# A change to a kernel

A Trainium2 kernel in raw Bass. Each change is traced through the code before it is run; then its result is given, and at the end why.

## The inputs

From the reference program:

~~~python
D_MODEL = 2048
BATCH = 1
SEQ = 256
DEPTH = 2
N_A = DEPTH // 2
N_B = DEPTH - N_A
DA_HEADS = 8
DA_HEAD_DIM = 128
DA_ROT = DA_HEAD_DIM // 4
DA_QKV = 3 * DA_HEADS * 2 * DA_HEAD_DIM
MLA_HEADS = 16
Q_LORA = 384
KV_LORA = 512
QK_NOPE = 128
QK_ROPE = 64
V_DIM = 128
D_FF = 4 * D_MODEL
ROPE_THETA = 500000.0
Q_BLOCK = 128
NORM_EPS = 1e-6
SUBLN_EPS = 1e-5
kernel_name = "yoco_diffattn_mla_hybrid"
_drawn_inputs = setup_inputs
def setup_inputs(seed: int = 0) -> dict:
    key = jax.random.key(seed)
    ks = jax.random.split(key, 24)
    f32 = jnp.float32
    def w(k, shape, fan_in):
        return jax.random.normal(k, shape, f32) * (fan_in ** -0.5)
    def gain(k, shape):
        return 1.0 + 0.02 * jax.random.normal(k, shape, f32)
    return {
        "x": jax.random.normal(ks[0], (BATCH, SEQ, D_MODEL), f32),
        "positions": jnp.broadcast_to(jnp.arange(SEQ, dtype=jnp.int32), (BATCH, SEQ)),
        "a_norm_g": gain(ks[1], (N_A, D_MODEL)),
        "a_w_qkv": w(ks[2], (N_A, D_MODEL, DA_QKV), D_MODEL),
        "a_lambda": 0.1 * jax.random.normal(ks[3], (N_A, 4, DA_HEAD_DIM), f32),
        "a_subln_g": gain(ks[4], (N_A, 2 * DA_HEAD_DIM)),
        "a_w_o": w(ks[5], (N_A, DA_HEADS * 2 * DA_HEAD_DIM, D_MODEL), DA_HEADS * 2 * DA_HEAD_DIM),
        "kv_in_norm_g": gain(ks[6], (D_MODEL,)),
        "w_dkv": w(ks[7], (D_MODEL, KV_LORA + QK_ROPE), D_MODEL),
        "kv_norm_g": gain(ks[8], (KV_LORA,)),
        "w_ukv": w(ks[9], (KV_LORA, MLA_HEADS * (QK_NOPE + V_DIM)), KV_LORA),
        "b_norm_g": gain(ks[10], (N_B, D_MODEL)),
        "b_w_dq": w(ks[11], (N_B, D_MODEL, Q_LORA), D_MODEL),
        "b_q_norm_g": gain(ks[12], (N_B, Q_LORA)),
        "b_w_uq": w(ks[13], (N_B, Q_LORA, MLA_HEADS * (QK_NOPE + QK_ROPE)), Q_LORA),
        "b_w_o": w(ks[14], (N_B, MLA_HEADS * V_DIM, D_MODEL), MLA_HEADS * V_DIM),
        "mlp_norm_g": gain(ks[15], (DEPTH, D_MODEL)),
        "w_up": w(ks[16], (DEPTH, D_MODEL, D_FF), D_MODEL),
        "w_down": w(ks[17], (DEPTH, D_FF, D_MODEL), D_FF),
        "final_norm_g": gain(ks[18], (D_MODEL,)),
    }
def setup_inputs(seed=0):
    import zlib
    import numpy as np
    out = dict(_drawn_inputs(seed))
    spreads = {}
    factors = {'a_subln_g': 4.101,
     'kv_in_norm_g': 8.0,
     'kv_norm_g': 8.0,
     'b_norm_g': 8.0,
     'b_q_norm_g': 8.0,
     'mlp_norm_g': 2.714,
     'final_norm_g': 2.868}
    for name, (base, spread) in spreads.items():
        noise = np.random.default_rng([zlib.crc32(name.encode()), seed]).standard_normal(out[name].shape)
        drawn = base * np.exp(spread * noise) if base else spread * noise
        out[name] = __import__('jax').numpy.asarray(drawn.astype(out[name].dtype))
    for name, factor in factors.items():
        out[name] = (out[name] * factor).astype(out[name].dtype)
    return out
~~~

## The kernel

This version passes the check below. Parts that the changes do not touch are left out, as marked.

~~~python
from contextlib import ExitStack
import concourse.bass as bass
import numpy as np
from concourse import mybir
F32 = mybir.dt.float32
F32R = mybir.dt.float32r
I32 = mybir.dt.int32
ALU = mybir.AluOpType
ACT = mybir.ActivationFunctionType
AX = mybir.AxisListType
P = 128
SEQ, D = 256, 2048
TT = SEQ // P
KC = D // P
NB = 512
DFF = 4 * D
DA_HEADS, DA_DIM, DA_ROT = 8, 128, 32
# ... lines 18 to 24 left out
KEYS = P + 2 * P
DA_PAIRS = DA_HEADS // 2
QUARTERS = DFF // D
JB = D // NB
MLA_PAIRS = MLA_HEADS // 2
B_QKV = 0
B_WO = B_QKV + 3 * DA_PAIRS
B_MLP = [B_WO + JB, 0]
# ... lines 33 to 36 left out
B_MLP[1] = B_BWO + JB
B_END = B_MLP[1] + 2 * JB * QUARTERS
U_UP, U_QUARTER = JB, JB + JB // 2
# ... lines 40 to 45 left out
G_A, G_MLP, G_KVIN, G_B, G_KV, G_Q, G_SUB, G_END, G_PAD = 0, (16, 32), 48, 64, 80, 84, 87, 89, 96
V_INIT, V_WO, V_MLP0, V_BWO, V_MLP1 = 0, 4, 8, 12, 16
TWO_PI = 2 * np.pi
def twelve_bit_parts(value, n):
    parts = []
    for _ in range(n):
        e = np.floor(np.log2(abs(value))) - 11
        part = np.trunc(value / 2.0 ** e) * 2.0 ** e
# ... lines 54 to 60 left out
def gain_columns(inputs):
    columns = np.zeros((P, G_PAD), np.float32)
    gains = [inputs["a_norm_g"][0], *inputs["mlp_norm_g"], inputs["kv_in_norm_g"], inputs["b_norm_g"][0],
# ... lines 64 to 68 left out
def trunk(nc, x, positions, a_w_qkv, a_lambda, a_w_o, w_dkv, w_ukv, b_w_dq, b_w_uq, b_w_o, w_up, w_down,
# ... lines 70 to 77 left out
    out_tok = out[0].rearrange("(t p) n -> p t n", p=P)
    with ExitStack() as ctx:
        def sb(name, shape, dt=F32):
            return ctx.enter_context(nc.sbuf_tensor(name, shape, dt))
        def psum(name, shape):
            return ctx.enter_context(nc.psum_tensor(name, shape, F32))
        def sem(name):
            return ctx.enter_context(nc.semaphore(name))
        xs = sb("xs", [P, TT, D])
        opA = sb("opA", [P, KC, 2, SEQ], F32R)
        opB = sb("opB", [P, KC, 2, SEQ], F32R)
        raw = sb("raw", [P, 4, 4, NB])
        whi = sb("whi", [P, 8, NB], F32R)
        wlo = sb("wlo", [P, 8, NB], F32R)
        stage = sb("stage", [P, TT, NB])
        gains_kv_qk = sb("gains_kv_qk", [P, G_PAD + KC * SEQ])
        gains, kv_qk = gains_kv_qk[:, 0:G_END], gains_kv_qk[:, G_PAD:G_PAD + KC * SEQ]
        kv_sb = kv_qk[:, 0:2 * TT * NB].rearrange("p (a t n) -> p a t n", a=2, t=TT)
        qkT = kv_qk[:, 2 * TT * NB:KC * SEQ].rearrange("p (a n) -> p a n", a=2)
        xT = kv_qk.rearrange("p (c t) -> p c t", c=KC)
# ... lines 98 to 106 left out
        junk = sb("junk", [P, 2, NB])
        mask = sb("mask", [P, KEYS])
        ident = sb("ident", [P, P])
# ... lines 110 to 115 left out
        neg_half = sb("neg_half", [P, 4])
        ones = sb("ones", [P, 2])
        xss = sb("xss", [P, 5, TT, JB])
        xms = sb("xms", [P, 5, TT])
# ... lines 120 to 125 stand in the diff
        nmax = sb("nmax", [P, 4, TT])
        bias = sb("bias", [P, 4, TT])
        rowsum = sb("rowsum", [P, 4, TT])
        rinv = sb("rinv", [P, 4, TT])
        rneg = sb("rneg", [P, 4, TT])
        oss = sb("oss", [P, 4])
        oms = sb("oms", [P, 4])
        ors = sb("ors", [P, 4])
        qT = qkT[:, 0, :].rearrange("p (h t) -> p h t", h=4)
        kT = qkT[:, 1, :].rearrange("p (h t) -> p h t", h=4)
# ... lines 136 to 141 stand in the diff
        wlo_up = wlo[:].rearrange("p (s c) (a n) -> p s (c a) n", s=4, a=2)
        lam_rows = sq_sb[:, 0:4 * P].rearrange("p (a n) -> p a n", a=4)
        trig = prob[:, 0, :].rearrange("p (s w) -> p s w", s=2)[:, :, 0:TT * 48].rearrange(
            "p s (t f) -> p s t f", t=TT)
# ... lines 146 to 150 left out
        acc = [psum(f"acc{s}", [P, 2, NB]) for s in range(2)]
        side = [psum(f"side{i}", [P, NB]) for i in range(4)]
# ... lines 153 to 155 left out
        first_hi = sem("first_hi")
        first_lo = sem("first_lo")
        dq_ready = [sem(f"dq_ready{r}") for r in range(4)]
        x_in = sem("x_in")
        xT_in = [sem(f"xT_in{i}") for i in range(KC // 2)]
        small_in = sem("small_in")
# ... lines 162 to 167 stand in the diff
        lam_step = sem("lam_step")
        hi_ready = sem("hi_ready")
        lo_ready = sem("lo_ready")
        pe_halves = sem("pe_halves")
        bank0_done = sem("bank0_done")
        last_tile = sem("last_tile")
        drained = [sem(f"drained{s}") for s in range(2)]
        xT_done = sem("xT_done")
        xT_hi = sem("xT_hi")
        xT_lo = sem("xT_lo")
        xsq = sem("xsq")
        x_sums = sem("x_sums")
        xstat = sem("xstat")
        x_last = sem("x_last")
        rs_ready = sem("rs_ready")
# ... lines 183 to 212 left out
        ckv_ready = sem("ckv_ready")
        latT_done = sem("latT_done")
        latT_hi = sem("latT_hi")
        latT_lo = sem("latT_lo")
# ... lines 217 to 222 stand in the diff
        @block.sync
        def _(sp):
            def quad(b, r, src, first=False):
                if not first:
                    sp.wait_ge(lo_ready, 8 * b + 2 * r - 6)
                sp.dma_start(raw[:, r, 0:src.shape[1], 0:src.shape[2]], src).then_inc(raw_ready[r], 16)
# ... lines 229 to 231 left out
            def whole_up(b, w, col):
                for r in range(4):
                    sp.wait_ge(lo_ready, 8 * b + 2 * r - 6)
                    sp.dma_start(raw[:, r].rearrange("p c (a n) -> p (c a) n", a=2),
                                 w[:, 8 * (r % 2):8 * (r % 2) + 8, bass.ds(col + SEQ * (r // 2), SEQ)]).then_inc(raw_ready[r], 16)
            def qkv(p, first):
                if first:
                    def xT_pair(i):
                        cols = slice(G_PAD + 2 * SEQ * i if i else 0, G_PAD + 2 * SEQ * (i + 1))
                        sp.dma_start(gains_kv_qk[:, cols], gains_x[:, cols]).then_inc(xT_in[i], 16)
                    def first_rows(c0, c1, landed):
                        c = c0 % 4
                        sp.dma_start(raw[:, c0 // 4, c:c + c1 - c0, :], W_QKV[:, c0:c1, 0:NB]).then_inc(landed, 16)
# ... lines 245 to 257 left out
                    sp.dma_start(invf[:], freqs).then_inc(small_in, 16)
# ... lines 259 to 265 left out
            for j in range(JB):
                sp.dma_start(xs[:, :, NB * j:NB * j + NB], x_tok[:, :, NB * j:NB * j + NB]).then_inc(x_in, 16)
# ... lines 268 to 271 left out
            def mlp(l):
                with sp.Fori(0, QUARTERS) as q:
                    with sp.Fori(0, JB) as j:
                        whole_up(B_MLP[l] + 2 * JB * q + j, W_UP[l], D * q + NB * j)
                    with sp.Fori(0, JB) as j:
                        whole(B_MLP[l] + 2 * JB * q + JB + j, W_DOWN[l], NB * j, row=KC * q)
            mlp(0)
            whole(B_DKV, W_DKV, 0)
            for r in range(4):
                quad(B_RQ, r, W_DKV[:, 4 * r:4 * r + 4, KV_LORA:KV_LORA + ROPE])
                sp.dma_start(raw[:, r, :, ROPE:ROPE + Q_LORA], W_DQ[:, 4 * r:4 * r + 4, :]).then_inc(dq_ready[r], 16)
            with sp.Fori(0, MLA_PAIRS // 2) as g:
                for u in range(2):
                    quad(B_MLA + g, 2 * u, W_UKV[:, :, bass.ds(2 * NB * g + NB * u, NB)])
                    quad(B_MLA + g, 2 * u + 1, W_UQ[:, :, bass.ds(2 * Q_LORA * g + Q_LORA * u, Q_LORA)])
            with sp.Fori(0, JB) as j:
# ... lines 288 to 296 stand in the diff
            nc.gpsimd.memset(neg_half[:], -0.5).then_inc(const_ready, 1)
            nc.gpsimd.memset(ident[:], 0.0).then_inc(const_ready, 1)
            nc.gpsimd.memset(mask[:], 0.0).then_inc(const_ready, 1)
            nc.gpsimd.memset(ones[:], 1.0).then_inc(const_ready, 1)
            pool.wait_ge(const_ready, 4)
            nc.gpsimd.affine_select(out=ident[:], in_=ident[:], compare_op=ALU.not_equal, fill=1.0, base=0,
# ... lines 303 to 308 left out
            def stream_scale(t):
                pool.wait_ge(xstat, 2 * t + 2)
                nc.gpsimd.tensor_tensor(rs[:, t, :], xms2[:, t, :], neg_half[:, 0:TT], ALU.pow).then_inc(rs_ready, 1)
# ... lines 312 to 315 left out
            with pool.Fori(0, DA_PAIRS) as p:
                sub_norm(p)
            stream_scale(2)
            for k in range(2):
# ... lines 320 to 327 stand in the diff
            def wait_bank(s, uses, bank):
                if not (isinstance(uses, int) and uses == 0):
                    pe.wait_ge(drained[s], 2 * uses - 1 + bank)
            def half_tok(b, hf, s, op, n=NB, chunks=2, first=False, last=False, uses=0, urgent=False):
                pe.wait_ge(lo_ready, 8 * b + hf + 1)
                place = 2 * (hf % 4)
                order = [(c, t) for c in range(chunks) for t in range(TT)]
                if urgent and (first or last):
                    order = [(c, t) for t in range(TT) for c in range(chunks)]
                for c, t in order:
                    if first and c == 0:
                        wait_bank(s, uses, t)
                    a_hi, a_lo = (op[c][i][:, P * t:P * t + P] for i in range(2))
                    w_hi, w_lo = whi[:, place + c, 0:n], wlo[:, place + c, 0:n]
                    o = acc[s][:, t, 0:n]
                    mm(o, a_hi, w_hi, start=first and c == 0, stop=False)
                    mm(o, a_hi, w_lo, start=False, stop=False)
                    done = mm(o, a_lo, w_hi, start=False, stop=last and c == chunks - 1)
                    if urgent and last and t == 0 and c == chunks - 1:
                        done.then_inc(bank0_done, 1)
                done.then_inc(pe_halves, 1)
            def chunks_of(buf, c0, n=2):
                return [[buf[:, c0 + c, i, :] for i in range(2)] for c in range(n)]
            def block_tok(b, s, uses, buf, n=NB, ready=None, aside=None, urgent=False):
                for hf in range(8):
                    if ready:
                        ready(hf)
                    half_tok(b, hf, s, chunks_of(buf, 2 * hf), n, first=hf == 0, last=hf == 7, uses=uses,
                             urgent=urgent)
# ... lines 357 to 380 stand in the diff
                    pe.wait_ge(drained[s], 2 * uses)
                if v >= 2:
                    pe.wait_ge(xT_lo, 4 * (v - 1))
                j = v % JB
                for k in range(2):
                    bank = side[2 * (v % 2) + k]
                    for cc in range(2):
                        for t in range(TT):
                            col = NB * j + P * (2 * k + cc)
                            done = tr(bank[:, SEQ * cc + P * t:SEQ * cc + P * t + P], xs[:, t, col:col + P], ident[:])
                    done.then_inc(xT_done, 1)
            def x_sum_squares():
                pe.wait_ge(x_sums, 5)
                for t in range(TT):
                    done = mm(side[3][:, t:t + 1], sum_sb[:, P * t:P * t + P], ones[:, 0:1], start=True, stop=True)
# ... lines 396 to 404 stand in the diff
                    pe.wait_ge(xT_hi, c + 1)
                    if c % 2 == 0:
                        pe.wait_ge(first_hi, c // 2 + 1)
                    else:
                        pe.wait_ge(hi_ready, c // 2 + 1)
                    for t in range(TT):
                        mm(acc[0][:, t, :], opA[:, c, 0, halves[t]], whi[:, c, :], start=c == 0, stop=False)
                    if c % 2 == 0:
                        pe.wait_ge(first_lo, c // 2 + 1)
                    else:
                        pe.wait_ge(lo_ready, c // 2 + 1)
                    for t in range(TT):
                        mm(acc[0][:, t, :], opA[:, c, 0, halves[t]], wlo[:, c, :], start=False, stop=False)
                    pe.wait_ge(xT_lo, c + 1)
                    for t in range(TT):
                        done = mm(acc[0][:, t, :], opA[:, c, 1, halves[t]], whi[:, c, :], start=False, stop=False)
                    if c % 2:
                        done.then_inc(pe_halves, 1)
# ... lines 423 to 444 left out
            def da_values(p, v_drained, banks_read=None):
# ... lines 446 to 448 left out
                for h in range(2):
                    pe.wait_ge(attnT_ready, 2 * p + h + 1)
                    cols = slice(2 * DA_DIM * h, 2 * DA_DIM * (h + 1))
# ... lines 452 to 463 left out
            def opA_ready(first):
                return lambda hf: pe.wait_ge(xT_lo, 4 * (first + hf // 2) + 4)
            def qkv(p, first):
                b = B_QKV + 3 * p
                prev = None if first else p - 1
                if first:
                    first_chunks()
                    for hf in range(2, 8):
                        pe.wait_ge(xT_lo, 2 * hf + 2)
# ... lines 473 to 479 left out
                aside = {3: lambda: transpose_qk(2 * p + 1, 2), 5: lambda: da_scores(p, first)}
                if not first:
                    aside[1] = lambda: transpose_o(prev)
                block_tok(b + 2, 0, 2 * p + 1, opA, urgent=True, aside=aside)
# ... lines 484 to 486 left out
            last = DA_PAIRS - 1
            block_tok(B_WO, 1, U_WO[1], opB, ready=lambda hf: pe.wait_ge(opB_lo, 2 * hf + 2), aside={
                2: lambda: transpose_attn(2 * last, 2, 4 * last + 4),
                3: lambda: da_values(last, 4 * last + 4),
                4: lambda: transpose_o(last)})
            def out_proj(b0, uses, v0):
                for j in range(1, JB):
                    s, ps = (j + 1) % 2, j % 2
# ... lines 495 to 514 stand in the diff
                    return [u[s] + U_QUARTER * q + j for s in range(2)]
                def up(q):
                    with pe.Fori(0, JB) as j:
                        block_feat(B_MLP[l] + 2 * JB * q + j, up_uses(q, j))
                def hidden_ready(q):
                    return lambda hf: pe.wait_ge(hid_lo, 2 * JB * (QUARTERS * l + q) + hf + 1)
                for j in range(JB):
                    block_feat(B_MLP[l] + j, up_uses(0, j), ready=None if j else opA_ready(v_in), aside={} if j else {
                        0: lambda: transpose_x(v_in + JB - 1, 0, u[0])})
                with pe.Fori(0, QUARTERS - 1) as q:
                    with pe.Fori(0, JB // 2) as i:
                        for k in range(2):
                            block_tok(B_MLP[l] + 2 * JB * q + JB + 2 * i + k, 1 - k, u[1 - k] + U_QUARTER * q + U_UP + i, opB,
                                      ready=hidden_ready(q))
                    up(q + 1)
                q = QUARTERS - 1
# ... lines 531 to 537 stand in the diff
                        aside[1] = lambda: transpose_x(v_out + j - 1, ps, u[ps] + U_QUARTER * q + U_UP + (j - 1) // 2 + 1)
                    block_tok(B_MLP[l] + 2 * JB * q + JB + j, s, u[s] + U_QUARTER * q + U_UP + j // 2, opB,
                              ready=hidden_ready(q), aside=aside)
            mlp(0, V_WO, V_MLP0)
            def transpose_ckv():
                pe.wait_ge(ckv_ready, TT)
                pe.wait_ge(xT_lo, 4 * (V_MLP0 + JB))
                for k in range(2):
                    for cc in range(2):
                        for t in range(TT):
                            col = P * (2 * k + cc)
                            done = tr(side[k][:, SEQ * cc + P * t:SEQ * cc + P * t + P], stage[:, t, col:col + P], ident[:])
# ... lines 550 to 553 left out
            def transpose_cq():
                pe.wait_ge(drained[0], 2 * (U_DKV[0] + 1))
                for c in range(3):
                    for t in range(TT):
                        bank, col = (side[3], SEQ * c) if c < 2 else (side[2], SEQ)
# ... lines 559 to 568 left out
            def half_kv(b, hf, op, first, uses):
                pe.wait_ge(lo_ready, 8 * b + hf + 1)
                place = 2 * (hf % 4)
                for c in range(2):
                    w_hi, w_lo = (w[:, place + c, :].rearrange("p (h a n) -> p h a n", h=2, a=2) for w in (whi, wlo))
                    c_hi, c_lo = op[c]
                    start, end = first and c == 0, not first and c == 1
# ... lines 576 to 584 left out
                    for t in range(TT):
                        o = acc[1][:, 1, SEQ * t:SEQ * t + SEQ].rearrange("p (h n) -> p h n", h=2)
                        a_hi, a_lo = (v[:, P * t:P * t + P] for v in (c_hi, c_lo))
# ... lines 588 to 602 left out
            def mla_scores(p):
                pe.wait_ge(drained[1], 2 * (U_MLA[1] + p) + 1)
                pe.wait_ge(qkT_ready, 2 * DA_PAIRS * 2 + 2 * p + 2)
                for h in range(2):
                    bank = side[3 * (1 - h)]
# ... lines 608 to 663 left out
        def _(act):
            fn = nc.scalar.activation
            def split(b, hf, kind=None):
                r = hf // 2
                c0, place = 2 * (hf % 2), 2 * (hf % 4)
# ... lines 669 to 676 left out
                if kind in ("dkv", "rq"):
                    for c in range(2):
                        k = 4 * r + c0 + c
                        parts = [(0, NB, G_KVIN)] if kind == "dkv" else [(0, ROPE, G_KVIN), (ROPE, ROPE + Q_LORA, G_B)]
                        for n0, n1, g in parts:
                            done = fn(whi[:, place + c, n0:n1], raw[:, r, c0 + c, n0:n1], ACT.Copy,
                                      scale=gains[:, g + k:g + k + 1])
# ... lines 684 to 686 left out
                done.then_inc(hi_ready, 1)
# ... lines 688 to 695 left out
            def used(b):
                act.wait_ge(pe_halves, 8 * b + 8)
            def x_squares(v, s, uses):
                j = v % JB
                for t in range(TT):
                    act.wait_ge(drained[s], 2 * uses + t - 1)
                    act.wait_ge(xsq, 2 * v + t - 1)
                    fn(junk[:, t, :], xs[:, t, NB * j:NB * j + NB], ACT.Square,
                       accum_out=xss[:, v // JB, t, j:j + 1]).then_inc(xsq, 1)
            def x_hi(v, gain):
                j = v % JB
                for k in range(2):
                    act.wait_ge(xT_done, 2 * (v - JB) + k + 1)
                    for cc in range(2):
                        c = JB * j + 2 * k + cc
                        g = {} if gain is None else {"scale": gains[:, gain + c:gain + c + 1]}
                        fn(opA[:, c, 0, :], side[2 * (v % 2) + k][:, SEQ * cc:SEQ * cc + SEQ], ACT.Copy,
                           **g).then_inc(xT_hi, 1)
            def start_tables():
                act.wait_ge(trig_step, 15)
                tables = ((cosA, 1, 0, 16, 1.0, 1.0), (sinA, 0, 0, 16, -1.0, 1.0), (cosB, 1, 16, 32, 1.0, 1.0),
                          (sinB, 0, 16, 32, -1.0, 1.0))
                for tab, k, f0, n, s0, s1 in tables:
                    fn(tab[:, :, 0:n], trig[:, k, :, f0:f0 + n], ACT.Sin, scale=s0)
# ... lines 720 to 729 stand in the diff
            def first_split(c, done):
                if c < 3:
                    act.wait_ge(first_ready[c], 16)
                else:
                    act.wait_ge(raw_ready[0], 16)
# ... lines 735 to 746 stand in the diff
            def drain_scaled(b, s, dst, scale, n=NB):
                act.wait_ge(bank0_done, b + 1)
                for t in range(TT):
                    if t:
                        used(b)
                    fn(dst(t), acc[s][:, t, 0:n], ACT.Copy, scale=scale(t)).then_inc(drained[s], 1)
            def drain_qkv(b, s, dst, i=None):
                act.wait_ge(rs_ready, 1)
                if i is not None and not (isinstance(i, int) and i == 0):
                    act.wait_ge(qkT_done, i)
                drain_scaled(b, s, lambda t: dst[:, t, :], lambda t: rs[:, 0, t:t + 1])
            def copy_qkT(i, dst, b0):
                act.wait_ge(qkT_done, i + 1)
                for k in range(2):
                    fn(dst[:, 2 * k:2 * k + 2, :], side[b0 + k][:].rearrange("p (h t) -> p h t", h=2),
                       ACT.Copy).then_inc(qkT_ready, 1)
# ... lines 763 to 769 left out
            def copy_attnT(heads_before, b0):
                for h in range(2):
                    act.wait_ge(attnT_done, heads_before + h + 1)
                    fn(attnT[:, h, :], side[b0 + h][:, 0:KEYS], ACT.Copy).then_inc(attnT_ready, 1)
            def o_squares(p):
                for h in range(2):
                    act.wait_ge(pv_done, 2 * p + h + 1)
                    for t in range(TT):
                        done = fn(junk[:, h, SEQ * t:SEQ * t + SEQ], side[h][:, SEQ * t:SEQ * t + SEQ], ACT.Square,
                                  accum_out=oss[:, 2 * h + t:2 * h + t + 1])
                done.then_inc(oss_ready, 1)
            def o_scale(p):
                act.wait_ge(ors_ready, p + 1)
                for t in range(TT):
                    done = fn(o_sb[:, 1, t, :], side[1][:, SEQ * t:SEQ * t + SEQ], ACT.Copy,
                              scale=ors[:, 2 + t:3 + t])
# ... lines 786 to 822 left out
            last = DA_PAIRS - 1
# ... lines 824 to 834 left out
            def mlp(l, v_in, v_out, nxt, squares_from):
                u = U_MLP[l]
                def cross_terms(b, h):
                    act.wait_ge(pe_halves, 8 * b + 4 * h + 4)
                    fn(up_sb[:, 0], acc[1 - h][:, :, SEQ:2 * SEQ], ACT.Copy).then_inc(cross_done, 1)
                def hid_hi_part(t, j, h):
                    act.wait_ge(sq_done, 2 * t + h + 1)
                    fn(opB[:, bass.ds(4 * j + 2 * h, 2), 0, :], sq[:, h], ACT.Copy).then_inc(hid_hi, 1)
# ... lines 843 to 858 left out
                for j in range(JB):
                    s = (j + 1) % 2
                    asides = {}
                    if v_out is not None and j:
                        asides[4] = lambda: x_hi(v_out + j - 1, None)
                    if l == 1 and j == JB - 1:
                        for hf in range(3, 8):
                            split(B_MLP[l] + 2 * JB * q + JB + j, hf)
                    else:
                        body(B_MLP[l] + 2 * JB * q + JB + j, asides, nxt=nxt if j == JB - 1 else None)
# ... lines 869 to 877 stand in the diff
                used(b)
                for t in range(TT):
                    fn(dst[:, t, 0:n], acc[s][:, t, 0:n], ACT.Copy, scale=rs[:, 2, t:t + 1]).then_inc(drained[s], 1)
                for t in range(TT):
# ... lines 882 to 884 left out
                    fn(junk[:, t, 0:n - c0], dst[:, t, c0:n], ACT.Square,
                       accum_out=lss[:, k, t:t + 1]).then_inc(lat_ss, 1)
            def ckv_scaled():
                act.wait_ge(lat_rs, 1)
                for t in range(TT):
                    fn(stage[:, t, :], stage[:, t, :], ACT.Copy, scale=lrs[:, 0, t:t + 1]).then_inc(ckv_ready, 1)
            def latent_hi(buf, c0, n, bank, gain, done_at):
                act.wait_ge(latT_done, done_at)
                for c in range(n):
                    b, col = bank(c)
                    fn(buf[:, c0 + c, 0, :], b[:, col:col + SEQ], ACT.Copy,
                       scale=gains[:, gain + c:gain + c + 1]).then_inc(latT_hi, 1)
# ... lines 897 to 903 left out
            for h in range(2):
                half = slice(ROPE * h, ROPE * h + ROPE)
                fn(krz[half, h, :], side[2][half, 0:SEQ], ACT.Copy).then_inc(krT_ready, 1)
            latent_hi(opA, 0, 3, lambda c: (side[3], SEQ * c) if c < 2 else (side[2], SEQ), G_Q, 3)
            def mla_drain_kv(b, hf, par):
                act.wait_ge(pe_halves, 8 * b + hf + 1)
                fn(kT[:, 0:2, :], acc[1][:, 0, :].rearrange("p (h t) -> p h t", h=2), ACT.Copy).then_inc(drained[1], 1)
                fn(kv_sb[:, par, :, 0:2 * VDIM], acc[1][:, 1, :].rearrange("p (t n) -> p t n", t=TT),
                   ACT.Copy).then_inc(drained[1], 1)
            def mla_drain_q(b, hf):
                act.wait_ge(pe_halves, 8 * b + hf + 1)
                for t in range(TT):
                    fn(stage[:, t, 0:Q_LORA], acc[0][:, t, 0:Q_LORA], ACT.Copy,
                       scale=lrs[:, 1, t:t + 1]).then_inc(drained[0], 1)
# ... lines 918 to 963 left out
            act.dma_start(g_out, final_norm_g.partition_broadcast(P)).then_inc(g_out_in, 16)
            mlp(1, V_BWO, None, None, V_MLP1)
            last_squares(0)
            for t in range(TT):
                act.wait_ge(rs_ready, 5 + t)
                act.wait_ge(xg_ready, 5 + t)
                fn(y_sb[2][:, t, :], y_sb[2][:, t, :], ACT.Copy, scale=rs[:, 4, t:t + 1]).then_inc(y2_ready, 1)
                act.wait_ge(y2_ready, t + 1)
# ... lines 972 to 977 stand in the diff
            def split(b, hf, kind=None):
                r = hf // 2
                c0, place = 2 * (hf % 2), 2 * (hf % 4)
                dve.wait_ge(hi_ready, 8 * b + hf + 1)
                if kind in ("dkv", "rq"):
                    for c in range(2):
                        k = 4 * r + c0 + c
                        parts = [(0, NB, G_KVIN)] if kind == "dkv" else [(0, ROPE, G_KVIN), (ROPE, ROPE + Q_LORA, G_B)]
                        for n0, n1, g in parts:
                            done = stt(out=wlo[:, place + c, n0:n1], in0=raw[:, r, c0 + c, n0:n1],
                                       scalar=gains[:, g + k:g + k + 1], in1=whi[:, place + c, n0:n1].bitcast(F32),
                                       op0=ALU.mult, op1=ALU.subtract)
# ... lines 990 to 993 left out
                done.then_inc(lo_ready, 1)
# ... lines 995 to 1002 left out
            def used(b):
                dve.wait_ge(pe_halves, 8 * b + 8)
            def x_lo(v, gain):
                j = v % JB
                for k in range(2):
                    dve.wait_ge(xT_hi, 4 * v + 2 * k + 2)
                    for cc in range(2):
                        c = JB * j + 2 * k + cc
                        src, hi = side[2 * (v % 2) + k][:, SEQ * cc:SEQ * cc + SEQ], opA[:, c, 0, :].bitcast(F32)
                        if gain is None:
                            tt_(opA[:, c, 1, :], src, hi, ALU.subtract).then_inc(xT_lo, 1)
# ... lines 1014 to 1029 left out
            def angles():
                dve.wait_ge(small_in, 48)
                tt_(lam_rows[:, 0:4:2, :], lam_rows[:, 0:4:2, :], lam_rows[:, 1:4:2, :], ALU.mult).then_inc(lam_step, 1)
                step(nc.vector.tensor_copy(pos_f[:], pos_i[:]))
                dve.wait_ge(lam_step, 1)
                nc.vector.tensor_reduce(lam_s[:, 0:2], lam_rows[:, 0:4:2, :], AX.X, ALU.add).then_inc(lam_step, 1)
# ... lines 1036 to 1048 left out
            def minus_turns(parts):
                for part in parts:
                    for turn in (turns_hi[:].bitcast(F32), turns_lo):
                        step(stt(out=trig, in0=turn, scalar=-part, in1=trig, op0=ALU.mult, op1=ALU.add))
            def last_angles():
                minus_turns(two_pi[1:])
                step(ts_(trig[:, 1], trig[:, 1], float(np.pi / 2), None, ALU.add))
                step(ts_(trig, trig, 3.1415925, -3.1415925, ALU.min, ALU.max))
            two_pi = twelve_bit_parts(TWO_PI, 3)
            def start_lambda():
                dve.wait_ge(lam_step, 3)
                tt_(lam_s[:, 4:5], lam_s[:, 3:4], lam_s[:, 2:3], ALU.subtract).then_inc(lam_step, 1)
                dve.wait_ge(lam_step, 4)
                ts_(lam_s[:, 5:6], lam_s[:, 4:5], LAM_INIT, None, ALU.subtract).then_inc(lam_step, 1)
                dve.wait_ge(tables_ready, 4)
# ... lines 1064 to 1074 stand in the diff
                if i == 1:
                    first = xT[:, 0:4, :].rearrange("p c t -> p (c t)")
                    tt_(sum_sb[:], first, quad, ALU.add).then_inc(x_sums, 1)
                else:
                    dve.wait_ge(x_sums, i - 1)
                    tt_(sum_sb[:], sum_sb[:], quad, ALU.add).then_inc(x_sums, 1)
            def x_fold_sums():
                for k, n in enumerate((2 * SEQ, SEQ)):
                    dve.wait_ge(x_sums, 3 + k)
                    tt_(sum_sb[:, 0:n], sum_sb[:, 0:n], sum_sb[:, n:2 * n], ALU.add).then_inc(x_sums, 1)
            def first_stats():
                dve.wait_ge(xstat, 1)
                ts_(xms2[:, 0, :], side[3][:, 0:TT], 1.0 / D, EPS, ALU.mult, ALU.add).then_inc(xstat, 1)
# ... lines 1088 to 1099 stand in the diff
            def rotate(view, cos, sin, heads, width, i, dest=None):
                h = width // 2
                def b(tab, c0, c1):
                    return tab[:, :, c0:c1].unsqueeze(2).to_broadcast([P, TT, heads, c1 - c0])
# ... lines 1104 to 1107 left out
                tt_(a, view, b(cos, 0, width), ALU.mult).then_inc(rope_parts, 1)
                tt_(c[:, :, :, 0:h], view[:, :, :, h:width], b(sin, 0, h), ALU.mult).then_inc(rope_parts, 1)
                tt_(c[:, :, :, h:width], view[:, :, :, 0:h], b(sin, h, width), ALU.mult).then_inc(rope_parts, 1)
                dve.wait_ge(rope_parts, 3 * i + 3)
                if dest is None:
                    tt_(view, a, c, ALU.add).then_inc(roped, 1)
                else:
                    shape = [P, TT, 2, width]
                    tt_(dest.rearrange("p t (h w) -> p t h w", h=2), a.to_broadcast(shape), c.to_broadcast(shape),
                        ALU.add).then_inc(roped, 1)
# ... lines 1118 to 1123 left out
            def softmax_bias(maps_before, m, bank, scale):
                dve.wait_ge(scores_done, maps_before + m + 1)
                tt_(prob[:, m, :], bank[:, 0:KEYS], mask[:], ALU.add).then_inc(masked, 1)
# ... lines 1127 to 1130 left out
                ts_(bias[:, m, :], nmax[:, m, :], -scale, None, ALU.mult).then_inc(bias_ready, 1)
# ... lines 1132 to 1134 left out
            def da_weights(p):
# ... lines 1136 to 1139 left out
                tiles = [(h, t, c0, c1) for h in range(2) for t, (c0, c1) in enumerate(((0, P), (P, KEYS)))]
# ... lines 1141 to 1190 left out
            last = DA_PAIRS - 1
# ... lines 1192 to 1288 left out
            def mla_weights(p):
# ... lines 1290 to 1292 left out
                for h in range(2):
                    for t, (c0, c1) in enumerate(((0, P), (P, KEYS))):
                        ts_(attn[:, h, c0:c1], prob[:, h, c0:c1], rinv[:, h, t:t + 1], None,
                            ALU.mult).then_inc(attn_ready, 1)
            def mla_lo(p):
                dve.wait_ge(opB_hi, 4 * DA_PAIRS + p + 1)
                tt_(opB[:, bass.ds(2 * p, 2), 1, :], side[1][:].rearrange("p (h t) -> p h t", h=2),
                    opB[:, bass.ds(2 * p, 2), 0, :].bitcast(F32), ALU.subtract).then_inc(opB_lo, 1)
# ... lines 1301 to 1323 left out
            out_proj(B_BWO, U_BWO, V_BWO, G_MLP[1])
            mlp(1, V_BWO, None, None)
            cols = slice(D - NB, D)
            dve.wait_ge(xsq, 2 * (V_MLP1 + JB - 1))
# ... lines 1328 to 1347 stand in the diff
    import concourse.bacc as _bacc
    from concourse.bass_utils import run_bass_kernel_spmd as _run
    nc = _bacc.Bacc("TRN2", target_bir_lowering=False, num_devices=1)
    arrays, args = {}, []
# ... lines 1352 to 1362 left out
~~~

## The check

Each version is built for the chip and then run in the instruction-level simulator with its race detector on. The run must end, and the outputs must be finite and agree with the reference within bounds. A version can fail by a data race, a semaphore race, a deadlock, NaN or inf, wrong values, a read of memory that it has not written, or a refusal by the build. The simulator fills memory that was never written with NaN and refuses most reads of bytes that still belong to an earlier tile.

## Change 1, to the kernel above

~~~diff
--- before.py
+++ after.py
@@ -120,6 +120,8 @@
         xms2 = sb("xms2", [P, 5, TT])
         rs = sb("rs", [P, 5, TT])
         xms_most = sb("xms_most", [P, TT])
+        xms_part = sb("xms_part", [P, 1])
+        xss_part = sb("xss_part", [P, 2])
         lss = sb("lss", [P, 2, TT])
         lms = sb("lms", [P, 2, TT])
         lrs = sb("lrs", [P, 2, TT])
@@ -136,6 +138,7 @@
         g_out = kv_qk[:, 2 * TT * NB:KC * SEQ]
         y_sb = [kv_sb[:, 0], kv_sb[:, 1], stage[:], o_sb[:].rearrange("p h t (a n) -> p (h t a) n", a=1).rearrange(
             "p (t k) n -> p t (k n)", t=TT)]
+        last_cols = (slice(0, SEQ), slice(SEQ, NB))
         sum_sb = junk[:].rearrange("p a n -> p (a n)")
         sq = sq_sb[:].rearrange("p (h f t) -> p h f t", h=2, f=2)
         whi_up = whi[:].rearrange("p (s c) (a n) -> p s (c a) n", s=4, a=2)
@@ -162,6 +165,7 @@
         g_out_in = sem("g_out_in")
         out_done = sem("out_done")
         const_ready = sem("const_ready")
+        zeros_ready = sem("zeros_ready")
         gains_ready = sem("gains_ready")
         trig_step = sem("trig_step")
         tables_ready = sem("tables_ready")
@@ -217,6 +221,7 @@
         krT_ready = sem("krT_ready")
         krz_clear = sem("krz_clear")
         xg_ready = sem("xg_ready")
+        y1_ready = sem("y1_ready")
         y2_ready = sem("y2_ready")
         out_ready = [sem("out_ready0"), sem("out_ready1")]
         block = ctx.enter_context(nc.Block())
@@ -288,9 +293,13 @@
                 whole(B_BWO + j, W_BO, NB * j)
             mlp(1)
             for t in range(TT):
-                for k, j in enumerate((0, 1, 3)):
-                    sp.wait_ge(out_ready[t], k + 1)
-                    sp.dma_start(out_tok[:, t, NB * j:NB * j + NB], y_sb[j][:, t, :]).then_inc(out_done, 16)
+                sp.wait_ge(out_ready[t], 1)
+                sp.dma_start(out_tok[:, t, 0:NB], y_sb[0][:, t, :]).then_inc(out_done, 16)
+                if t == 0:
+                    sp.wait_ge(out_ready[0], 2)
+                    sp.dma_start(out_tok[:, 0, 3 * NB:4 * NB], y_sb[3][:, 0, :]).then_inc(out_done, 16)
+                sp.wait_ge(y1_ready, t + 1)
+                sp.dma_start(out_tok[:, t, NB:2 * NB], y_sb[1][:, t, :]).then_inc(out_done, 16)
             sp.wait_ge(out_done, 16 * JB * TT)
         @block.gpsimd
         def _(pool):
@@ -320,8 +329,12 @@
                 pool.wait_ge(lat_ms, k + 1)
                 nc.gpsimd.tensor_tensor(lrs[:, k, :], lms[:, k, :], neg_half[:, 0:TT], ALU.pow).then_inc(lat_rs, 1)
             for t in range(TT):
-                pool.wait_ge(xstat, 11 + t)
+                pool.wait_ge(xstat, 11 + 2 * t)
                 nc.gpsimd.tensor_tensor(rs[:, 4, t:t + 1], xms2[:, 4, t:t + 1], neg_half[:, 0:1], ALU.pow).then_inc(rs_ready, 1)
+                pool.wait_ge(rs_ready, 5 + t)
+                pool.wait_ge(xg_ready, 3 + t)
+                nc.gpsimd.tensor_scalar(y_sb[1][:, t, :], y_sb[1][:, t, :], rs[:, 4, t:t + 1], None,
+                                        ALU.mult).then_inc(y1_ready, 1)
         @block.tensor
         def _(pe):
             mm, tr = nc.tensor.matmul, nc.tensor.transpose
@@ -357,24 +370,31 @@
                     if aside and hf in aside:
                         aside[hf]()
             def block_feat(b, uses, ready=None, aside=None):
+                def high(h, g):
+                    pe.wait_ge(hi_ready, 8 * b + 4 * h + g + 1)
+                    for c in range(4):
+                        for f in range(2):
+                            first = g == 0 and c == 0
+                            if first:
+                                wait_bank(1 - h, uses[1 - h], f)
+                            done = mm(acc[1 - h][:, f, :], whi_up[:, g, c, P * f:P * f + P], opA[:, 4 * g + c, :, :],
+                                      start=first, stop=g == 3 and c == 3, skip_group_check=True)
+                    if g >= 2:
+                        done.then_inc(pe_halves, 1)
+                def low(h, g):
+                    pe.wait_ge(lo_ready, 8 * b + 4 * h + g + 1)
+                    for c in range(4):
+                        for f in range(2):
+                            done = mm(acc[1 - h][:, f, SEQ:2 * SEQ], wlo_up[:, g, c, P * f:P * f + P],
+                                      opA[:, 4 * g + c, 0, :], start=False, stop=False, skip_group_check=True)
+                    if g < 2:
+                        done.then_inc(pe_halves, 1)
                 for h in range(2):
-                    a = acc[1 - h]
-                    for g in range(4):
-                        if ready and h == 0:
+                    for part, g in ((high, 0), (high, 1), (low, 0), (low, 1), (low, 2), (low, 3), (high, 2), (high, 3)):
+                        if ready and h == 0 and (part is high) == (g < 2):
                             ready(2 * g)
-                        pe.wait_ge(hi_ready, 8 * b + 4 * h + g + 1)
-                        tiles = [(c, f) for c in range(4) for f in range(2)]
-                        for c, f in tiles:
-                            if g == 0 and c == 0:
-                                wait_bank(1 - h, uses[1 - h], f)
-                            mm(a[:, f, :], whi_up[:, g, c, P * f:P * f + P], opA[:, 4 * g + c, :, :],
-                               start=g == 0 and c == 0, stop=False, skip_group_check=True)
-                        pe.wait_ge(lo_ready, 8 * b + 4 * h + g + 1)
-                        for c, f in tiles:
-                            done = mm(a[:, f, SEQ:2 * SEQ], wlo_up[:, g, c, P * f:P * f + P], opA[:, 4 * g + c, 0, :],
-                                      start=False, stop=g == 3 and c == 3, skip_group_check=True)
-                        done.then_inc(pe_halves, 1)
-                        if aside and h == 0 and g in aside:
+                        part(h, g)
+                        if aside and h == 0 and part is high and g in aside:
                             aside[g]()
             def transpose_x(v, s=None, uses=None):
                 if s is not None:
@@ -396,9 +416,10 @@
                 done.then_inc(xstat, 1)
             def keep_busy(n):
                 for _ in range(n):
-                    tr(side[2][:, 0:P], ident[:], ident[:])
+                    mm(side[2][:, 0:P], junk[:, 0, 0:P], junk[:, 0, 0:P], start=True, stop=True)
+            pe.wait_ge(zeros_ready, 1)
+            keep_busy(10)
             pe.wait_ge(const_ready, 5)
-            keep_busy(19)
             def first_chunks():
                 for c in range(4):
                     halves = [slice(P * t, P * t + P) for t in range(TT)]
@@ -495,20 +516,26 @@
                     block_tok(b0 + j, s, uses[s] + j // 2, opB, aside={
                         1: lambda: transpose_x(v0 + j - 1, ps, uses[ps] + (j - 1) // 2 + 1)})
             out_proj(B_WO, U_WO, V_WO)
-            def last_block(b, s, uses):
+            def last_block(b, s, uses, other_uses):
                 for hf in range(4):
                     half_tok(b, hf, s, chunks_of(opB, 2 * hf), first=hf == 0, uses=uses, urgent=True)
-                for t in range(TT):
-                    for hf in range(4, 8):
-                        pe.wait_ge(lo_ready, 8 * b + hf + 1)
-                        for c in range(2):
-                            a_hi, a_lo = (opB[:, 2 * hf + c, i, P * t:P * t + P] for i in range(2))
-                            w_hi, w_lo = whi[:, 2 * (hf % 4) + c, :], wlo[:, 2 * (hf % 4) + c, :]
-                            o = acc[s][:, t, :]
-                            mm(o, a_hi, w_hi, start=False, stop=False)
-                            mm(o, a_hi, w_lo, start=False, stop=False)
-                            done = mm(o, a_lo, w_hi, start=False, stop=hf == 7 and c == 1)
-                    done.then_inc(last_tile, 1)
+                def products(o, t, hf, cols, alone, end):
+                    pe.wait_ge(lo_ready, 8 * b + hf + 1)
+                    for c in range(2):
+                        a_hi, a_lo = (opB[:, 2 * hf + c, i, P * t:P * t + P] for i in range(2))
+                        w_hi, w_lo = whi[:, 2 * (hf % 4) + c, cols], wlo[:, 2 * (hf % 4) + c, cols]
+                        mm(o, a_hi, w_hi, start=alone and c == 0, stop=False)
+                        mm(o, a_hi, w_lo, start=False, stop=False)
+                        done = mm(o, a_lo, w_hi, start=False, stop=end and c == 1)
+                    if end:
+                        done.then_inc(last_tile, 1)
+                for hf in range(4, 8):
+                    products(acc[s][:, 0, :], 0, hf, slice(0, NB), False, hf == 7)
+                for hf in range(4, 7):
+                    products(acc[s][:, 1, :], 1, hf, slice(0, NB), False, hf == 6)
+                for k in range(2):
+                    wait_bank(1 - s, other_uses, k)
+                    products(acc[1 - s][:, k, 0:SEQ], 1, 7, last_cols[k], True, True)
             def mlp(l, v_in, v_out):
                 u = U_MLP[l]
                 def up_uses(q, j):
@@ -531,7 +558,8 @@
                 for j in range(JB):
                     s, ps = (j + 1) % 2, j % 2
                     if l == 1 and j == JB - 1:
-                        last_block(B_MLP[l] + 2 * JB * q + JB + j, s, u[s] + U_QUARTER * q + U_UP + j // 2)
+                        last_block(B_MLP[l] + 2 * JB * q + JB + j, s, u[s] + U_QUARTER * q + U_UP + j // 2,
+                                   u[ps] + U_QUARTER * q + U_UP + (j - 1) // 2 + 1)
                         continue
                     aside = {}
                     if v_out is not None and j:
@@ -720,10 +748,12 @@
                     fn(tab[:, :, n:2 * n], trig[:, k, :, f0:f0 + n], ACT.Sin, scale=s1).then_inc(tables_ready, 1)
                 act.wait_ge(lam_step, 2)
                 fn(lam_s[:, 2:4], lam_s[:, 0:2], ACT.Exp).then_inc(lam_step, 1)
+            def x_first_chunk(c):
+                fn(opA[:, c, 0, :], xT[:, c, :], ACT.Copy, scale=gains[:, G_A + c:G_A + c + 1]).then_inc(xT_hi, 1)
             def x_first(i):
                 act.wait_ge(xT_in[i], 16)
-                for c in (2 * i, 2 * i + 1):
-                    fn(opA[:, c, 0, :], xT[:, c, :], ACT.Copy, scale=gains[:, G_A + c:G_A + c + 1]).then_inc(xT_hi, 1)
+                x_first_chunk(2 * i)
+                x_first_chunk(2 * i + 1)
             def x_first_squares(i):
                 act.wait_ge(xT_lo, 4 * i + 4)
                 fn(xT[:, 4 * i:4 * i + 4, :], xT[:, 4 * i:4 * i + 4, :], ACT.Square).then_inc(xsq, 2)
@@ -735,12 +765,13 @@
                 fn(whi[:, c, :], raw[:, 0, c, :], ACT.Copy).then_inc(done, 1)
             act.wait_ge(const_ready, 1)
             fn(rope_a[:, 0, 0, 0:4], neg_half[:], ACT.Copy)
-            x_first(0)
-            first_split(0, first_hi)
-            first_split(1, hi_ready)
-            x_first(1)
-            first_split(2, first_hi)
-            first_split(3, hi_ready)
+            for c in range(4):
+                act.wait_ge(xT_in[c // 2], 16)
+                x_first_chunk(c)
+                if c % 2 == 0:
+                    first_split(c, first_hi)
+                else:
+                    first_split(c, hi_ready)
             x_first(2)
             split(0, 2)
             x_first(3)
@@ -869,9 +900,14 @@
                     if l == 0 or j < JB - 1:
                         x_squares(squares_from + j, s, u[s] + U_QUARTER * q + U_UP + j // 2 + 1)
             def last_squares(t):
-                act.wait_ge(x_last, t + 1)
-                act.wait_ge(xsq, 2 * (V_MLP1 + JB - 1) + t - 1)
-                fn(junk[:, t, :], xs[:, t, D - NB:D], ACT.Square, accum_out=xss[:, 4, t, JB - 1:JB]).then_inc(xsq, 1)
+                if t == 0:
+                    act.wait_ge(x_last, 1)
+                    fn(junk[:, 0, :], xs[:, 0, D - NB:D], ACT.Square, accum_out=xss[:, 4, 0, JB - 1:JB]).then_inc(xsq, 1)
+                    return
+                for k in range(2):
+                    act.wait_ge(x_last, k + 3)
+                    fn(junk[:, 1, last_cols[k]], xs[:, 1, D - NB + SEQ * k:D - NB + SEQ * (k + 1)], ACT.Square,
+                       accum_out=xss_part[:, k:k + 1]).then_inc(xsq, 1)
             mlp(0, V_WO, V_MLP0, "dkv", V_MLP0)
             def latent(k, b, s, dst, n, c0):
                 act.wait_ge(rs_ready, 3)
@@ -972,6 +1008,8 @@
                 act.dma_start(out_tok[:, t, 2 * NB:3 * NB], y_sb[2][:, t, :]).then_inc(out_done, 16)
                 if t == 0:
                     last_squares(1)
+            act.wait_ge(out_ready[1], 2)
+            act.dma_start(out_tok[:, 1, 3 * NB:4 * NB], y_sb[3][:, 1, :]).then_inc(out_done, 16)
         @block.vector
         def _(dve):
             tt_, ts_, stt = nc.vector.tensor_tensor, nc.vector.tensor_scalar, nc.vector.scalar_tensor_tensor
@@ -1064,11 +1102,13 @@
             neg_lam = lam_s[:, 5:6]
             def other_gains():
                 ts_(gains[:, G_SUB:G_END], gains[:, G_SUB:G_END], 1.0 - LAM_INIT, None, ALU.mult).then_inc(gains_ready, 1)
+            def x_first_chunk(c):
+                dve.wait_ge(xT_hi, c + 1)
+                stt(out=opA[:, c, 1, :], in0=xT[:, c, :], scalar=gains[:, G_A + c:G_A + c + 1],
+                    in1=opA[:, c, 0, :].bitcast(F32), op0=ALU.mult, op1=ALU.subtract).then_inc(xT_lo, 1)
             def x_first(i):
-                for c in (2 * i, 2 * i + 1):
-                    dve.wait_ge(xT_hi, c + 1)
-                    stt(out=opA[:, c, 1, :], in0=xT[:, c, :], scalar=gains[:, G_A + c:G_A + c + 1],
-                        in1=opA[:, c, 0, :].bitcast(F32), op0=ALU.mult, op1=ALU.subtract).then_inc(xT_lo, 1)
+                x_first_chunk(2 * i)
+                x_first_chunk(2 * i + 1)
             def x_first_sum(i):
                 quad = xT[:, 4 * i:4 * i + 4, :].rearrange("p c t -> p (c t)")
                 dve.wait_ge(xsq, 2 * i + 2)
@@ -1088,12 +1128,13 @@
             def first_split(c, ready, done):
                 dve.wait_ge(ready, c // 2 + 1)
                 tt_(wlo[:, c, :], raw[:, 0, c, :], whi[:, c, :].bitcast(F32), ALU.subtract).then_inc(done, 1)
-            x_first(0)
-            first_split(0, first_hi, first_lo)
-            first_split(1, hi_ready, lo_ready)
-            x_first(1)
-            first_split(2, first_hi, first_lo)
-            first_split(3, hi_ready, lo_ready)
+            nc.vector.memset(junk[:, 0, 0:P], 0.0).then_inc(zeros_ready, 1)
+            for c in range(4):
+                x_first_chunk(c)
+                if c % 2 == 0:
+                    first_split(c, first_hi, first_lo)
+                else:
+                    first_split(c, hi_ready, lo_ready)
             x_first(2)
             split(0, 2)
             x_first(3)
@@ -1328,20 +1369,36 @@
             nc.vector.tensor_reduce(xms[:, 4, :], xss[:, 4, :, 0:JB - 1], AX.X, ALU.add).then_inc(xstat, 1)
             dve.wait_ge(xstat, 9)
             ts_(xms_most[:], xms[:, 4, :], 1.0 / D, EPS, ALU.mult, ALU.add).then_inc(xstat, 1)
-            for t in range(TT):
-                dve.wait_ge(last_tile, t + 1)
-                stt(out=xs[:, t, cols], in0=acc[0][:, t, :], scalar=rs[:, 3, t:t + 1], in1=xs[:, t, cols], op0=ALU.mult,
+            def add_last(t, bank, part, k):
+                x_part = xs[:, t, D - NB + part.start:D - NB + part.stop]
+                dve.wait_ge(last_tile, k)
+                stt(out=x_part, in0=bank, scalar=rs[:, 3, t:t + 1], in1=x_part, op0=ALU.mult,
                     op1=ALU.add).then_inc(x_last, 1)
-                dve.wait_ge(x_last, t + 1)
-                tt_(y_sb[3][:, t, :], xs[:, t, cols], g_out[:, cols], ALU.mult).then_inc(xg_ready, 1)
-                dve.wait_ge(xsq, 2 * (V_MLP1 + JB - 1) + t + 1)
-                dve.wait_ge(xstat, 10)
-                ts_(xms2[:, 4, t:t + 1], xss[:, 4, t, JB - 1:JB], 1.0 / D, xms_most[:, t:t + 1], ALU.mult,
-                    ALU.add).then_inc(xstat, 1)
+            def with_gain(t, part, k):
+                columns = slice(D - NB + part.start, D - NB + part.stop)
+                dve.wait_ge(x_last, k)
+                tt_(y_sb[3][:, t, part], xs[:, t, columns], g_out[:, columns], ALU.mult).then_inc(xg_ready, 1)
+            def scaled(t, squares, most, k):
+                dve.wait_ge(xsq, 2 * (V_MLP1 + JB - 1) + k)
+                dve.wait_ge(xstat, 9 + k)
+                ts_(xms2[:, 4, t:t + 1], squares, 1.0 / D, most, ALU.mult, ALU.add).then_inc(xstat, 1)
                 dve.wait_ge(rs_ready, 5 + t)
-                dve.wait_ge(xg_ready, 2 * (JB - 1) + t + 1)
-                for j in (0, 1, 3):
+                dve.wait_ge(xg_ready, 2 * (JB - 1) + k)
+                for j in (0, 3):
                     ts_(y_sb[j][:, t, :], y_sb[j][:, t, :], rs[:, 4, t:t + 1], None, ALU.mult).then_inc(out_ready[t], 1)
+            add_last(0, acc[0][:, 0, :], slice(0, NB), 1)
+            with_gain(0, slice(0, NB), 1)
+            scaled(0, xss[:, 4, 0, JB - 1:JB], xms_most[:, 0:1], 1)
+            add_last(1, acc[0][:, 1, :], slice(0, NB), 2)
+            dve.wait_ge(x_last, 2)
+            add_last(1, acc[1][:, 0, 0:SEQ], last_cols[0], 3)
+            with_gain(1, last_cols[0], 3)
+            dve.wait_ge(xsq, 2 * (V_MLP1 + JB - 1) + 2)
+            dve.wait_ge(xstat, 11)
+            ts_(xms_part[:], xss_part[:, 0:1], 1.0 / D, xms_most[:, 1:2], ALU.mult, ALU.add).then_inc(xstat, 1)
+            add_last(1, acc[1][:, 1, 0:SEQ], last_cols[1], 4)
+            with_gain(1, last_cols[1], 4)
+            scaled(1, xss_part[:, 1:2], xms_part[:], 3)
 _INS = ["x", "positions", "a_w_qkv", "a_lambda", "a_w_o", "w_dkv", "w_ukv", "b_w_dq", "b_w_uq", "b_w_o", "w_up",
         "w_down", "final_norm_g"]
 def kernel(**inputs):
~~~

### Trace

1. The hunks, in order.
   - New tiles `xms_part` [P,1] and `xss_part` [P,2]; `last_cols` = columns 0:256 and 256:512.
   - New semaphores `zeros_ready`, `y1_ready`.
   - SP output DMAs reordered. GpSimd scales `y_sb[1]`, and its `xstat` waits become 11 + 2t.
   - `block_feat` order becomes high 0,1, low 0-3, high 2,3.
   - `keep_busy` multiplies `junk` instead of `ident`, before `const_ready`.
   - `last_block` puts half 7 of t=1 into `acc[1-s]`, in two column halves.
   - ACT and DVE interleave the first four chunks per chunk.
   - `last_squares(1)` is in two parts; ACT issues one more DMA.
   - The DVE tail uses `add_last`, `with_gain`, `scaled`.

2. Space and operands. Twelve bytes of payload per partition are added, which is small. `nc.gpsimd.tensor_scalar` touches only SBUF, so GpSimd's lack of PSUM access is not met. The `keep_busy` operands are fp32 SBUF [128,128], the output `side[2][:, 0:P]` is 512 bytes of one bank.

3. Is `junk` written before PE reads it? `nc.vector.memset(junk[:, 0, 0:P], 0.0).then_inc(zeros_ready, 1)` writes precisely the columns read, and PE waits for 1. ACT's first instructions write `rope_a` and `opA`, not `junk`, and DVE's memset has no wait in front of it, so it cannot be blocked by PE here.

4. Who overwrites `junk` after that? `sum_sb` is `junk`, and `tt_(sum_sb[:], first, quad, ALU.add)` waits only for `xsq` 4. ACT's squares wait for `xT_lo` 8, which does not name PE. Does anything put PE's ten matmuls ahead of it? The whi slots hold eight chunks, so the split of half 4 reuses half 0's slot and needs `pe_halves`, whose first increment follows `keep_busy` on PE. If the sums come after that split the order holds. The lines that place `x_first_sum` are left out, so this stays a residual risk; what is printed shows no crossing.

5. First chunks. ACT c=0..3: waits `xT_in[0]`, `[0]`, `[1]`, `[1]`, giving `xT_hi` 1..4, with `first_hi` 1, `hi_ready` 1, `first_hi` 2, `hi_ready` 2. DVE waits `xT_hi` c+1, then c//2+1 of the right semaphore. The counts PE waits for are the same, and ACT waits for nothing from DVE here. The gains arrive with `xT_in[0]`. Closed.

6. `block_feat`, increments. For each h: low 0, low 1, high 2, high 3 give four. Increment 1 comes after high 0 and low 0, so both slots of g=0 are read; increment 3 comes after high 2, with low 2 earlier. MATMULs complete in program order, so `cross_terms` at `8 * b + 4 * h + 4` sees every product.

7. `block_feat`, accumulation. `start` is set only at g=0, c=0 for each f, and each `acc[1-h][:, f, :]` is one 2 KiB bank. Low adds to columns 256:512 after high 0 has written the whole bank. The final stop has moved to high 3, and the Trainium skill's PSUM page gives `last_mm` no effect. The values agree up to order.

8. `block_feat`, readiness. `(part is high) == (g < 2)` calls `ready` in high 0, high 1, low 2, low 3: the first use of each chunk group. For g=3 it awaits `xT_lo` of v_in+3, whose transpose is aside 0, issued after high 0, hence earlier. Could ACT's or DVE's conversion of it be behind a split that needs a later increment? Splits of halves 4 and 5 need increments 1 and 2, made by low 0 and low 1 before low 3. Only a placement after half 6 would need high 2. The printed `asides[4]` of `x_hi` is for down blocks; the placement for this block is left out. No cycle follows from the printed lines.

9. `last_block`. At j=3, s=0 and ps=1, so `acc[1-s]` is `acc[1]`. `last_tile`: t=0 after half 7 gives 1; t=1 after half 6 gives 2; k=0 gives 3; k=1 gives 4. `other_uses` ends in (3-1)//2+1 = 2; set 1 was used at j=0 (0) and j=2 (1), so 2 is the next use. `wait_bank` asks for `drained[1]` 2·uses−1+k, that is, bank k drained. Each k starts its own bank, so no other partial sum loses its bits. DVE reads `acc[0]` bank 0, bank 1, `acc[1]` banks 0, 1, each after its own `last_tile` count and with no later PE write to that bank. Half 7 covers both chunks, so the sum for t=1 is complete.

10. DVE tail counts. `x_last`: 1, 2, then 3 and 4. The part adds read `xs` written by the second add, ordered by `dve.wait_ge(x_last, 2)`. `with_gain` waits 1, 3, 4. `xg_ready`: 6 earlier, then 7, 8, 9; `scaled` waits 6+1 and 6+3. `xstat`: reduce 9, most 10, t=0 11, part 12, t=1 13; `scaled` waits 10 and 12, GpSimd 11 and 13.

11. Squares. `xsq` base is 2·19 = 38. ACT makes 39, 40, 41; DVE waits 39, 40, 41. The removed `xsq` wait guarded `junk`: `x_last` 1 is made after DVE's printed `dve.wait_ge(xsq, 2 * (V_MLP1 + JB - 1))`, so the older `junk` writes are done. The two parts write different columns of `junk` and `xss_part`. The mean is part 0/D + the rest + part 1/D, the same sum.

12. GpSimd and `y_sb[1]`. It waits for its own `rs_ready` 5+t before reading `rs`, which GpSimd needs. Is `xg_ready` 3+t enough? The loop that makes the six is left out. With j outermost, y1 is numbers 3 and 4. With t outermost, t=0 is number 2, and t=1 comes after `xstat` 13, which follows DVE's wait for `xg_ready` 7. Either order is covered. DVE now scales only 0 and 3, so nobody else writes `y_sb[1]`.

13. Output. `out_ready[t]`: block 0 gives 1, block 3 gives 2. SP issues five DMAs, ACT three: 8 × 16 = 16·JB·TT. ACT's t=1 wait for `rs_ready` 6 needs `xsq` 41, issued by `last_squares(1)` after t=0, so it does not wait on itself. SP's t=0 wait for `y1_ready` 1 needs none of DVE's t=1 calls of `add_last`, `with_gain` and `scaled`. No cycle.

14. Weighing. All printed counts close. The riskiest new access is PE's read of `junk` ahead of its reuse as `sum_sb`, closed if the sums follow the half-4 split's `pe_halves` wait, which is left out; next is `low(3)`'s `ready`, closed by aside 0 after `high(0)` and the increments of low 0 and low 1. The forecast is a pass.

Verdict before the run: it passes the check (chance of passing: 79 in 100).

### Result

The version passed the check.

## Why change 1 passed

A near version failed with a data race:

~~~text
PsumBankConflict: PSUM bank conflict (core 0): DVE READ(acc0) and the earlier PE WRITE(acc0) both use PSUM bank 1, partitions 0-31, and nothing orders them: the earlier instruction is PE instruction #10306 and engine DVE is only synchronized with PE instructions through #10300.
Prior Instruction I-6467 :  PE Matmult out=[dt.float32@acc0_set+768:[[1024, 128], [1, 256]]] in=[dt.float32r@whi_set+3840:[[4096, 128], [1, 256]], dt.float32r@opB_set+8064:[[8192, 128], [1, 128]]] start_tensor_calc=False stop_tensor_calc=True tile_size=(128, 128) tile_position=(0, 0)  update:S[last_tile]++1
[cut]
~~~

From that version to this one (the hunks that bear on the fault; 2 others are left out):

~~~diff
--- before.py
+++ after.py
@@ -517,20 +517,24 @@
                         1: lambda: transpose_x(v0 + j - 1, ps, uses[ps] + (j - 1) // 2 + 1)})
             out_proj(B_WO, U_WO, V_WO)
-            def last_block(b, s, uses):
+            def last_block(b, s, uses, other_uses):
                 for hf in range(4):
-                    half_tok(b, hf, s, chunks_of(opB, 2 * hf), first=hf == 0, uses=uses, urgent=True, columns=True)
-                for t in range(TT):
-                    for hf in range(4, 8):
-                        pe.wait_ge(lo_ready, 8 * b + hf + 1)
-                        for cols in last_cols if t == 1 and hf == 7 else (slice(0, NB),):
-                            for c in range(2):
-                                a_hi, a_lo = (opB[:, 2 * hf + c, i, P * t:P * t + P] for i in range(2))
-                                w_hi, w_lo = whi[:, 2 * (hf % 4) + c, cols], wlo[:, 2 * (hf % 4) + c, cols]
-                                o = acc[s][:, t, cols]
-                                mm(o, a_hi, w_hi, start=False, stop=False, skip_group_check=True)
-                                mm(o, a_hi, w_lo, start=False, stop=False, skip_group_check=True)
-                                done = mm(o, a_lo, w_hi, start=False, stop=hf == 7 and c == 1, skip_group_check=True)
-                            if hf == 7:
-                                done.then_inc(last_tile, 1)
+                    half_tok(b, hf, s, chunks_of(opB, 2 * hf), first=hf == 0, uses=uses, urgent=True)
+                def products(o, t, hf, cols, alone, end):
+                    pe.wait_ge(lo_ready, 8 * b + hf + 1)
+                    for c in range(2):
+                        a_hi, a_lo = (opB[:, 2 * hf + c, i, P * t:P * t + P] for i in range(2))
+                        w_hi, w_lo = whi[:, 2 * (hf % 4) + c, cols], wlo[:, 2 * (hf % 4) + c, cols]
+                        mm(o, a_hi, w_hi, start=alone and c == 0, stop=False)
+                        mm(o, a_hi, w_lo, start=False, stop=False)
+                        done = mm(o, a_lo, w_hi, start=False, stop=end and c == 1)
+                    if end:
+                        done.then_inc(last_tile, 1)
+                for hf in range(4, 8):
+                    products(acc[s][:, 0, :], 0, hf, slice(0, NB), False, hf == 7)
+                for hf in range(4, 7):
+                    products(acc[s][:, 1, :], 1, hf, slice(0, NB), False, hf == 6)
+                for k in range(2):
+                    wait_bank(1 - s, other_uses, k)
+                    products(acc[1 - s][:, k, 0:SEQ], 1, 7, last_cols[k], True, True)
             def mlp(l, v_in, v_out):
                 u = U_MLP[l]
@@ -555,5 +559,6 @@
                     s, ps = (j + 1) % 2, j % 2
                     if l == 1 and j == JB - 1:
-                        last_block(B_MLP[l] + 2 * JB * q + JB + j, s, u[s] + U_QUARTER * q + U_UP + j // 2)
+                        last_block(B_MLP[l] + 2 * JB * q + JB + j, s, u[s] + U_QUARTER * q + U_UP + j // 2,
+                                   u[ps] + U_QUARTER * q + U_UP + (j - 1) // 2 + 1)
                         continue
                     aside = {}
@@ -901,5 +906,5 @@
                     return
                 for k in range(2):
-                    act.wait_ge(x_last, k + 2)
+                    act.wait_ge(x_last, k + 3)
                     fn(junk[:, 1, last_cols[k]], xs[:, 1, D - NB + SEQ * k:D - NB + SEQ * (k + 1)], ACT.Square,
                        accum_out=xss_part[:, k:k + 1]).then_inc(xsq, 1)
@@ -1365,12 +1370,13 @@
             dve.wait_ge(xstat, 9)
             ts_(xms_most[:], xms[:, 4, :], 1.0 / D, EPS, ALU.mult, ALU.add).then_inc(xstat, 1)
-            def last_columns(t, part, k):
-                c0 = D - NB + part.start
-                x_part = xs[:, t, c0:c0 + part.stop - part.start]
+            def add_last(t, bank, part, k):
+                x_part = xs[:, t, D - NB + part.start:D - NB + part.stop]
                 dve.wait_ge(last_tile, k)
-                stt(out=x_part, in0=acc[0][:, t, part], scalar=rs[:, 3, t:t + 1], in1=x_part, op0=ALU.mult,
+                stt(out=x_part, in0=bank, scalar=rs[:, 3, t:t + 1], in1=x_part, op0=ALU.mult,
                     op1=ALU.add).then_inc(x_last, 1)
+            def with_gain(t, part, k):
+                columns = slice(D - NB + part.start, D - NB + part.stop)
                 dve.wait_ge(x_last, k)
-                tt_(y_sb[3][:, t, part], x_part, g_out[:, c0:c0 + part.stop - part.start], ALU.mult).then_inc(xg_ready, 1)
+                tt_(y_sb[3][:, t, part], xs[:, t, columns], g_out[:, columns], ALU.mult).then_inc(xg_ready, 1)
             def scaled(t, squares, most, k):
                 dve.wait_ge(xsq, 2 * (V_MLP1 + JB - 1) + k)
@@ -1381,11 +1387,16 @@
                 for j in (0, 3):
                     ts_(y_sb[j][:, t, :], y_sb[j][:, t, :], rs[:, 4, t:t + 1], None, ALU.mult).then_inc(out_ready[t], 1)
-            last_columns(0, slice(0, NB), 1)
+            add_last(0, acc[0][:, 0, :], slice(0, NB), 1)
+            with_gain(0, slice(0, NB), 1)
             scaled(0, xss[:, 4, 0, JB - 1:JB], xms_most[:, 0:1], 1)
-            last_columns(1, last_cols[0], 2)
+            add_last(1, acc[0][:, 1, :], slice(0, NB), 2)
+            dve.wait_ge(x_last, 2)
+            add_last(1, acc[1][:, 0, 0:SEQ], last_cols[0], 3)
+            with_gain(1, last_cols[0], 3)
             dve.wait_ge(xsq, 2 * (V_MLP1 + JB - 1) + 2)
             dve.wait_ge(xstat, 11)
             ts_(xms_part[:], xss_part[:, 0:1], 1.0 / D, xms_most[:, 1:2], ALU.mult, ALU.add).then_inc(xstat, 1)
-            last_columns(1, last_cols[1], 3)
+            add_last(1, acc[1][:, 1, 0:SEQ], last_cols[1], 4)
+            with_gain(1, last_cols[1], 4)
             scaled(1, xss_part[:, 1:2], xms_part[:], 3)
 _INS = ["x", "positions", "a_w_qkv", "a_lambda", "a_w_o", "w_dkv", "w_ukv", "b_w_dq", "b_w_uq", "b_w_o", "w_up",
~~~

It could most easily have broken in the last down block, where DVE starts draining t=1 before PE has finished it. The rule is in the message and the Trainium skill's PSUM page: PE writing and DVE reading one bank and quadrant must be ordered, even on disjoint columns.

The near version kept both column halves of half 7 in `acc[s][:, t, cols]`. DVE's `acc[0][:, t, part]` with k=2 read columns 0:256 of bank 1 after `last_tile` 2. PE was still due six matmuls (two chunks, three products) on columns 256:512 of that bank. The message shows this: the write is at `acc0_set+768`, that is 512 + 256, and DVE is synchronised through #10300, six short of #10306. The pair is named, though the exact DVE line is only likely `last_columns(1, last_cols[0], 2)`.

This version ends bank 1 of `acc[0]` at half 6 (`hf == 6`) and puts half 7 in `products(acc[1 - s][:, k, 0:SEQ], 1, 7, last_cols[k], True, True)`: a separate bank per column half, each with its own `last_tile` count. DVE reads bank k of `acc[1]` while PE writes, at most, the other bank. `wait_bank(1 - s, other_uses, k)` waits for that bank's earlier drain, and `x_last` 2 orders the extra add.

The trace in hindsight. The forecast was right. Step 9 decided it: `last_tile` 1 to 4, one bank per count, "no later PE write to that bank". The recounts agree: `xsq` 38 then 39, 40, 41; `xstat` 10 to 13; `xg_ready` 7, 8, 9; eight DMAs. 

Step 14 ranked `junk` and `low(3)` above the bank split, which the near version's message shows to be the sharper risk. Steps 4 and 8 rested on left-out lines (the place of the sums, the `x_hi` order); step 12 met one too (the loop making six `xg_ready`) but covered either order. The pass settles them for the simulator: no race on `junk` or `y_sb[1]` and no deadlock was reported; on a chip, not run.

To carry over. When a matmul output is split by columns so that another engine can drain the first part early, check that the parts lie in different PSUM banks and that each bank's last write precedes the semaphore count its reader waits for.
